# A change to a kernel

A Trainium2 kernel in Tile. Each change is traced through the code before it is run; then its result is given, and at the end why.

## The inputs

From the reference program:

~~~python
D_MODEL = 1024
BATCH = 1
SEQ = 256
DEPTH = 1
DEC_BATCH = 1
DEC_SEQ = 512
PAST_LEN = 128
RW = D_MODEL // 2
RN = 64
RH = RW // RN
DECAY_LORA = 64
AAA_LORA = 64
GATE_LORA = 160
GN_EPS = 64e-5
GW = D_MODEL - RW
GH = 4
GV = GW // GH
GK = GV // 2
GK_LORA = 16
GATE_NORM = 16.0
CHUNK = 64
GLA_EPS = 1e-5
R_COLS = 3 * RW + 2 * DECAY_LORA + 2 * AAA_LORA + GATE_LORA
G_COLS = 2 * GH * GK + GH * GV + GK_LORA + GH * GV
N_IN = R_COLS + G_COLS
N_MEM = 256
X_HEADS = 4
X_HD = D_MODEL // X_HEADS
D_FF = 4 * D_MODEL
NORM_EPS = 1e-6
kernel_name = 'hymba_rwkv7_gla_sandwich_encoder'
~~~

The reference program's inputs, by name, type and shape:

~~~text
x_prompt: float32 [1, 256, 1024]
x_sample: float32 [1, 512, 1024]
mem_prompt: float32 [1, 256, 1024]
mem_sample: float32 [1, 256, 1024]
g_mix_pre: float32 [1, 1024]
w_in: float32 [1, 1024, 3504]
mu_prev: float32 [1, 1952]
mu_next: float32 [1, 1952]
w0_f: float32 [1, 512]
w2_f: float32 [1, 64, 512]
w0_b: float32 [1, 512]
w2_b: float32 [1, 64, 512]
a0_f: float32 [1, 512]
a2_f: float32 [1, 64, 512]
a0_b: float32 [1, 512]
a2_b: float32 [1, 64, 512]
g2: float32 [1, 160, 512]
k_k: float32 [1, 512]
k_a: float32 [1, 512]
r_k: float32 [1, 8, 64]
lnx_w: float32 [1, 512]
lnx_b: float32 [1, 512]
gk2_f: float32 [1, 16, 256]
gkb_f: float32 [1, 256]
gk2_b: float32 [1, 16, 256]
gkb_b: float32 [1, 256]
gla_norm_w: float32 [1, 128]
w_out: float32 [1, 1024, 1024]
g_mix_post: float32 [1, 1024]
g_x_pre: float32 [1, 1024]
g_mem: float32 [1, 1024]
wq_x: float32 [1, 1024, 1024]
wkv_x: float32 [1, 1024, 2048]
wo_x: float32 [1, 1024, 1024]
g_x_post: float32 [1, 1024]
g_ffn_pre: float32 [1, 1024]
w_ff1: float32 [1, 1024, 4096]
w_ff2: float32 [1, 4096, 1024]
g_ffn_post: float32 [1, 1024]
~~~

## The kernel

This version passes the check below. Parts that the changes do not touch are left out, as marked.

~~~python
from contextlib import ExitStack
import concourse.bass as bass
import concourse.tile as tile
from concourse import mybir
from concourse.masks import make_identity
from concourse._compat import with_exitstack
F32 = mybir.dt.float32
F32R = mybir.dt.float32r
AF = mybir.ActivationFunctionType
ALU = mybir.AluOpType
PSUM = bass.MemoryType.PSUM
DRAM = bass.MemoryType.DRAM
PE = mybir.EngineType.PE
P = 128
D = 1024
KD = 8
T = 768
SEQS = ((0, 512), (512, 256))
NCH = 12
# ... lines 20 to 22 left out
WBUFS = 4
# ... lines 24 to 27 left out
def kernel_body(ctx: ExitStack, tc: tile.TileContext, I, y_prompt, y_sample):
# ... lines 29 to 33 left out
    def dma(out, in_):
        return nc.sync.dma_start(out=out, in_=in_)
# ... lines 36 to 41 left out
                reason="psum group order",
            )
        return ins
    x_in = (I["x_sample"][0], I["x_prompt"][0])
    y_out = (y_sample[0], y_prompt[0])
    def x_rows(i):
        return x_in[0][i * P:(i + 1) * P, :] if i < 4 else x_in[1][(i - 4) * P:(i - 3) * P, :]
    def y_rows(i):
        return y_out[0][i * P:(i + 1) * P, :] if i < 4 else y_out[1][(i - 4) * P:(i - 3) * P, :]
# ... lines 51 to 57 stand in the diff
        return ps.tile([P, 512], F32, tag="d", bufs=2, name=name)
    def psm(name):
        return ps.tile([P, 512], F32, tag="m", bufs=2, name=name)
    def psc(name):
        return ps.tile([P, 512], F32, tag="c", bufs=3, name=name)
    def psn(name):
        return ps.tile([P, 512], F32, tag="n", bufs=1, name=name)
    turn = [0]
    def pst(name):
        turn[0] += 1
        return (psc, psn)[turn[0] % 2](name)
    psy = psc
    hT_hi = hp.tile([P, KD, T], F32R, tag="hh", name="hT_hi")
    hT_lo = hp.tile([P, KD, T], F32R, tag="hl", name="hT_lo")
    rk_cm = tc.tile_pool(name="rk", bufs=1, reuse_waits="tile")
    rk = rk_cm.__enter__()
    lp_cm = tc.tile_pool(name="lp", bufs=1, reuse_waits="tile")
    lp = lp_cm.__enter__()
    ident = cp.tile([P, P], F32, name="ident")
    make_identity(nc, ident)
# ... lines 78 to 89 left out
    def tri_mask(name, cmps):
        m = cp.tile([P, 2, 64], F32, name=name)
        pool.memset(m, 1.0)
        for d, step in enumerate((1, -1)):
# ... lines 94 to 97 left out
    def bc(ap, n):
        return ap.unsqueeze(1).broadcast_to([ap.shape[0], n, ap.shape[1]])
    def fl(ap):
        return ap.rearrange("p a b -> p (a b)")
    def bl(ap, n):
        return ap.unsqueeze(2).broadcast_to([ap.shape[0], ap.shape[1], n])
    HS = (slice(0, 64), slice(64, 128))
# ... lines 105 to 109 left out
    def split(hi, lo, src, lo_eng=None):
        if lo_eng is pool:
            pool.tensor_copy(out=hi, in_=src)
        else:
            act.activation(out=hi, in_=src, func=AF.Copy)
        (lo_eng or pool).tensor_tensor(out=lo, in0=src, in1=hi, op=ALU.subtract)
    nraw = [0]
    def load_split(src, hi, lo, lo_eng=None):
        for c0 in range(0, src.shape[-1], 256):
            cs = slice(c0, min(c0 + 256, src.shape[-1]))
            with tc.high_priority():
                raw = wp.tile([P, 256], F32, tag=("wr", "wh", "wl")[nraw[0] % 3], bufs=WBUFS, name="raw")[:, 0:cs.stop - c0]
                nraw[0] += 1
                dma(raw, src[:, cs])
                split(hi[:, cs], lo[:, cs], raw, lo_eng)
    def load_split2(src, hi, lo, lo_eng=None):
        for c0 in range(0, src.shape[-1], 512):
            cs = slice(c0, min(c0 + 512, src.shape[-1]))
            with tc.high_priority():
                raw = lo[:, cs].bitcast(F32)
                dma(raw, src[:, cs])
                split(hi[:, cs], lo[:, cs], raw, lo_eng)
    def rstd_of(sp, src, eps, n, tag, junk=None):
        if junk is None:
            junk = sp.tile([P, n], F32, tag=tag + "j", bufs=1, name="junk")
        ss = sp.tile([P, 1], F32, tag=tag + "s", bufs=4, name="ss")
        act.activation(out=junk, in_=src, func=AF.Square, accum_out=ss)
        ms = sp.tile([P, 1], F32, tag=tag + "m", bufs=4, name="ms")
        pool.tensor_scalar(out=ms, in0=ss, scalar1=1.0 / n, scalar2=eps, op0=ALU.mult, op1=ALU.add)
        rs = sp.tile([P, 1], F32, tag=tag + "r", bufs=4, name="rs")
        pool.tensor_tensor(out=rs, in0=ms, in1=neg_half, op=ALU.pow)
        return rs
    def gain_row(sp, name, tag="grow"):
        g = sp.tile([P, D], F32, tag=tag, bufs=1, name="grow")
        dma(g, I[name].broadcast_to([P, D]))
        return g
    def pre_norm(sp, xt, tag, g, xn=None, junk=None):
        rs = rstd_of(sp, xt, 1e-6, D, tag, junk)
        if xn is None:
            xn = sp.tile([P, D], F32, tag=tag + "xn", bufs=2, name="xn")
        dve.scalar_tensor_tensor(out=xn, in0=xt, scalar=rs, in1=g, op0=ALU.mult, op1=ALU.mult)
        return xn
    def half_to_channels(xn, half, i, hi, lo, psf=psm):
        ts_ = slice(i * P, (i + 1) * P)
        k0 = half * 4
        pt = psf("ptr")
        blocks = [x[:, k:k + P] for x in xn for k in range(0, x.shape[-1], P)]
        for k, b in enumerate(blocks):
            pe.transpose(out=pt[:, k * P:(k + 1) * P], in_=b, identity=ident)
        pt = pt.rearrange("p (k x) -> p k x", k=4)
        act.activation(out=hi[:, k0:k0 + 4, ts_], in_=pt, func=AF.Copy)
        dve.tensor_tensor(out=lo[:, k0:k0 + 4, ts_], in0=pt, in1=hi[:, k0:k0 + 4, ts_], op=ALU.subtract)
    def to_channels(xn, i, hi, lo):
        for half in range(2):
            half_to_channels([xn[:, half * 512:half * 512 + 512]], half, i, hi, lo)
    def load_block(parts, m, kd=KD, tag="w", kg=2, bufs=WBUFS, raw_bufs=WBUFS, pool_=None):
        sp = pool_ or wp
        res = []
        for k0 in range(0, kd, kg):
            with tc.high_priority():
                raw = sp.tile([P, kg, m], F32, tag=tag + "r", bufs=raw_bufs, name="wraw")
                for src, c0 in parts:
                    dma(raw[:, :, c0:c0 + src.shape[-1]], src[k0 * P:(k0 + kg) * P, :].rearrange("(k p) c -> p k c", p=P))
                hi = sp.tile([P, kg, m], F32R, tag=tag + "h", bufs=bufs, name="whi")
                lo = sp.tile([P, kg, m], F32R, tag=tag + "l", bufs=bufs, name="wlo")
                split(hi, lo, raw)
                res += [(hi[:, k, :], lo[:, k, :]) for k in range(kg)]
        return res
    def load_into(parts, m, hi, lo):
        his, los = ([t[:, k, :] for t in ts for k in range(t.shape[1])] for ts in (hi, lo))
        n = hi[0].shape[1]
        for k0 in range(0, KD, 2):
            raw = wp.tile([P, 2, m], F32, tag=("wr", "wh", "wl")[nraw[0] % 3], bufs=WBUFS, name="wraw")
# ... lines 183 to 188 left out
    def mm3(out, pairs):
        n = 3 * len(pairs)
        i = 0
        for (ah, al), (bh, bl) in pairs:
            for a, b in ((ah, bh), (ah, bl), (al, bh)):
                pe.matmul(out=out, lhsT=a, rhs=b, start=(i == 0), stop=(i == n - 1))
                i += 1
    def channels_product(w, m, hi, lo, seqs=SEQS, wc0=0):
        res = []
        for c0, n in seqs:
            pd = psd("pd")
            mm3(pd[0:m, 0:n], [((wh[:, wc0:wc0 + m], wl[:, wc0:wc0 + m]),
                                (hi[:, k, c0:c0 + n], lo[:, k, c0:c0 + n])) for k, (wh, wl) in enumerate(w)])
            res.append((c0, n, pd))
        return res
# ... lines 204 to 214 left out
        xts[i] = lp.tile([P, D], F32, tag="lo", bufs=6, name=f"xt{i}")
# ... lines 216 to 218 left out
    def small_load(i):
# ... lines 220 to 229 left out
        small_w.append((w, m, lp.tile([m, T], F32, name=f"small{i}")))
# ... lines 231 to 233 left out
    rows = lp.tile([P, P], F32, name="rows")
# ... lines 235 to 247 left out
    def shift_evac(res, mu, dst, m=P):
        for c0, n, pd in res:
# ... lines 250 to 257 left out
    with tc.high_priority(offset=9000):
# ... lines 259 to 276 left out
    g_mix = lp.tile([P, D], F32, tag="grow", name="g_mix")
# ... lines 278 to 285 left out
    def small_part(i, part):
        w, m, st = small_w[i]
        c0 = (512, 0, 256)[part]
        pd = small_ps[i][:, c0:c0 + 256] if part else psn("pd")[:, 0:256]
# ... lines 290 to 326 left out
    gz = dp.tile([4, P, T], F32, name="gz")
# ... lines 328 to 344 left out
    def to_places(dst, src, d):
        src = src.rearrange("p (q c) x -> p q (c x)", c=2) if len(src.shape) == 3 else             src.rearrange("p (q c) h x -> p q (c h x)", c=2)
# ... lines 347 to 353 left out
    def rk_(tag, shape=None):
        return rk.tile(shape or [P, T], F32, tag=tag, name=tag)
    def rkv_block(p, i, dst):
        c0, mu = ((512, 4), (0, 0), (1024, 8))[i]
# ... lines 358 to 378 left out
        c0 = (1952, 2208, 2992, 2464)[g] + i * P
        w = load_block([(w_cols(c0, P), 0)], P)
        ot = hp.tile([P, T], F32, tag="gd", bufs=2, name="gd")
        for c, n, pd in channels_product(w, P, hT_hi, hT_lo):
# ... lines 383 to 388 left out
    if True:
# ... lines 390 to 403 left out
        def halves(name, t, lo_eng=None):
            hi = lp.tile(list(t.shape), F32R, name=f"{name}_hi")
            lo = lp.tile(list(t.shape), F32R, name=f"{name}_lo")
# ... lines 407 to 421 left out
        with tc.high_priority(offset=3000):
            for p in range(4):
                cs = slice(p * P, (p + 1) * P)
                for kind in (0, 2):
                    ots = [lp.tile([P, T], F32, tag="lo", bufs=6, name="lo_t") for _ in range(2)]
# ... lines 427 to 437 left out
                ots = [lp.tile([P, T], F32, tag="lo", bufs=6, name="lo_t") for _ in range(2)]
# ... lines 439 to 464 left out
    mp_cm = tc.tile_pool(name="mp", bufs=1, reuse_waits="tile")
# ... lines 466 to 471 left out
        tdz.append(mp.tile([P, NCH, 32], F32, name=f"tdz{d}"))
# ... lines 473 to 480 left out
    def pt_(tag, bufs=1):
        return mp.tile([P, T], F32, tag=tag, bufs=bufs, name=tag)
    def v3(ap, lo=0, hi=P):
        return ap[lo:hi, :].rearrange("p (c t) -> p c t", t=64)
    def head_sums(src, fn, psf=psn, seqs=SEQS):
        for c0, n in seqs:
# ... lines 487 to 506 left out
        kd = st["kds"] if d == 0 else wc
# ... lines 508 to 528 left out
        for c0, n in ((0, 8), (8, 4)):
# ... lines 530 to 598 left out
        st = dict(p=p, k=k_)
        with tc.high_priority(offset=2000):
# ... lines 601 to 604 left out
        with tc.high_priority(offset=2000):
            inverses(sts[p])
    def joined(p):
        with tc.high_priority(offset=6000):
# ... lines 609 to 650 left out
    with tc.tile_pool(name="gp", bufs=1, reuse_waits="tile") as gp:
# ... lines 652 to 656 left out
        def gla_head(h):
            qs, ks, z, vn = (slot_(4 * (h % 2) + i) for i in range(4))
# ... lines 659 to 691 left out
            at = ks.rearrange("p (c x t) -> p c x t", x=2, t=64)
# ... lines 693 to 719 left out
            for c0, n in ((0, 4), (8, 2)):
                for par in range(2):
                    pt = psm("gds").rearrange("p (c e) -> p c e", e=P)
                    cs = [c0 + par + 2 * i for i in range(n)]
                    rs = slice(par * 64, par * 64 + 64)
# ... lines 725 to 733 left out
            for c0, n in SEQS:
                po = psy("go")
                prev = None
                for c in range(0, n, P):
                    for j in range(2):
                        cc, tk = (c0 + c) // 64 + j, slice(c0 + c + 64 * j, c0 + c + 64 * j + 64)
# ... lines 740 to 782 left out
    mq1_cm = tc.tile_pool(name="mq1", bufs=1, reuse_waits="tile")
# ... lines 784 to 820 left out
    def step(st, x, j, pc):
        (xv, a_, bkt, rbk, tp), sl, us = at_step(x, j)
        first = x != 1 and j == 0
# ... lines 824 to 827 left out
        for i, u in enumerate(us):
            for h, hs in enumerate(HS):
                rs = HS[1 - h] if first else slice(0, P)
# ... lines 831 to 845 left out
        if nxt:
# ... lines 847 to 849 left out
            t1 = mq1.tile([P, 2, 64], F32, tag="t1", bufs=3, name="t1")
# ... lines 851 to 875 left out
    def finish(st, seqs=SEQS, tiles=None, mixed=None):
# ... lines 877 to 880 left out
        cs = slice(a, b)
        head_sums(pa, lambda c0, n, pt: dve.scalar_tensor_tensor(
            out=pa[:, c0:c0 + n], in0=pt[:, 0:n], scalar=-1.0 / 64, in1=pa[:, c0:c0 + n], op0=ALU.mult, op1=ALU.add), psm, seqs)
        act.activation(out=pb[:, cs], in_=pa[:, cs], func=AF.Square)
        head_sums(pb, lambda c0, n, pt: act.activation(
            out=pb[:, c0:c0 + n], in_=pt[:, 0:n], func=AF.Ln, bias=eps_gn, scale=1.0 / 64), psm, seqs)
        act.activation(out=pb[:, cs], in_=pb[:, cs], func=AF.Exp, scale=-0.5)
        dve.scalar_tensor_tensor(out=pa[:, cs], in0=pa[:, cs], scalar=cvc("lnx_w", p), in1=pb[:, cs], op0=ALU.mult, op1=ALU.mult)
        dma(bon[:, cs], bond[p][:, cs])
        dve.scalar_tensor_tensor(out=pa[:, cs], in0=bon[:, cs], scalar=cvc("lnx_b", p), in1=pa[:, cs], op0=ALU.add, op1=ALU.add)
        dma(gt[:, cs], lora[p, 4][:, cs])
        dve.tensor_tensor(out=pa[:, cs], in0=pa[:, cs], in1=gt[:, cs], op=ALU.mult)
        if mixed:
            split(mixed[0][:, cs], mixed[1][:, cs], pa[:, cs], dve)
        else:
            dma(mixd[p], pa)
    def memory():
        hi, lo = (mq2.tile([P, KD, 512], F32R, name=n) for n in ("mem_hi", "mem_lo"))
        res = [(hi[:, k, :], lo[:, k, :]) for k in range(KD)]
        for k in range(KD):
            load_split(memd[k], *res[k])
        return res
    def memory_block(mem, b):
        w = load_block([(wkv[:, b * P:(b + 1) * P], 0)], P)
        pd, prev = psd("pd"), None
        for k, (wh, wl) in enumerate(w):
            for i, (x, y) in enumerate(((wh, mem[k][0]), (wh, mem[k][1]), (wl, mem[k][0]))):
                for c0 in (0, 256):
                    prev = order_after(pe.matmul(
                        out=pd[:, c0:c0 + 256], lhsT=x, rhs=y[:, c0:c0 + 256],
                        start=(k + i + c0 == 0), stop=(k + i + c0 == KD + 257)), prev)
        if b >= KD:
            ot = mq2.tile([P, 512], F32, tag="mo", bufs=1, name="mo")
            with tc.high_priority():
                act.activation(out=ot, in_=pd, func=AF.Copy)
            pd = psd("kvt")
            for j in range(4):
                pe.transpose(out=pd[:, j * P:(j + 1) * P], in_=ot[:, j * P:(j + 1) * P], identity=ident)
        ot = mq2.tile([P, 512], F32, tag="mo", bufs=1, name="mo")
        with tc.high_priority():
            act.activation(out=ot, in_=pd, func=AF.Copy)
        if b < KD:
            dma(kvk[b], ot)
        else:
            dma(kvv[:, :, (b - KD) * P:(b - KD + 1) * P].rearrange("j p e -> p j e"),
# ... lines 926 to 929 left out
    def prods(p, gs):
        if 0 <= p < 4:
            with tc.high_priority(offset=3000):
                for g in gs:
                    products(sts[p], g)
    def stage(q):
        jobs = []
        if q:
            jobs.append((sts[q - 1], 1))
        if q < 4:
            sts[q]["ya"] = yas[q % 3]
            jobs += [(sts[q], 0), (sts[q], 2)]
        pcs = [psc("rec") for _ in jobs]
        for j in range(4):
            with tc.high_priority(offset=4000):
                for (st, x), pc in zip(jobs, pcs):
# ... lines 946 to 954 left out
    hp_cm.__exit__(None, None, None)
    mq2_cm = tc.tile_pool(name="mq2", bufs=1, reuse_waits="tile")
    mq2 = mq2_cm.__enter__()
# ... lines 958 to 967 left out
    with tc.high_priority(offset=2000):
        finish(sts[0])
    joined(3)
    for q in (2, 3):
        stage(q)
        with tc.high_priority(offset=2000):
# ... lines 974 to 979 left out
    planes += [mp.tile([P, T], F32R, tag=t, bufs=4 if t == "lsb" else n, name="mix_" + t)
               for t, n in (("wa", 1), ("wb", 1), ("wc", 1), ("r", 1), ("kds", 1), ("kk", 2), ("px", 1), ("tt0", 1), ("tt1", 1),
                            ("lsb", 2)) for _ in range(n)]
    mix = {k: (planes[2 * i], planes[2 * i + 1]) for i, k in enumerate(order)}
    mo = [mp.tile([P, T], F32, tag="lsb", bufs=4, name="mo") for _ in range(2)]
    tiles = (mq2.tile([P, T], F32, tag="fb", name="fb"), *mo)
    with tc.high_priority(offset=2000):
        finish(sts[3], SEQS[1:], tiles, mix[3])
    stage(4)
# ... lines 989 to 995 stand in the diff
    planes = []
    for n in ("snf", "sqf"):
        t = mp.tile([P, 2, 512], F32R, tag=n, name="w_" + n)
        planes += [t[:, 0, :], t[:, 1, :]]
    for g in (0, 4, 1, 5):
        t = mq1.tile([P, 5, 512], F32R, tag=f"pl{g}", name=f"w_pl{g}")
        planes += [t[:, i, :] for i in range(5)]
    planes += [mq1.tile([P, 512], F32R, tag="bkg", bufs=3, name="w_bkg") for _ in range(3)]
# ... lines 1004 to 1006 left out
    for i, k in enumerate(order):
        pl = planes[4 * i:4 * i + 4]
        wt[k] = pl[0:2], pl[2:4]
        for half in range(2):
            load_split(I["w_out"][0][k * P:(k + 1) * P, half * 512:half * 512 + 512], wt[k][0][half], wt[k][1][half],
                       lo_eng=dve)
    x1d = dp.tile([T, D], F32, name="x1d")
    x2d = dp.tile([T, D], F32, name="x2d")
    def load_half(sp, w, c0, kd=KD, kg=2, bufs=4):
        return load_block([(w[:, c0:c0 + 512], 0)], 512, kd=kd, tag="W", kg=kg, bufs=bufs, raw_bufs=2, pool_=sp)
    def tokens_product(w, hi, lo, i, kd=KD):
        pd = psd("pd")
        ts_ = slice(i * P, (i + 1) * P)
        mm3(pd, [((hi[:, k, ts_], lo[:, k, ts_]), w[k]) for k in range(kd)])
        return pd
    CS = (slice(0, 512), slice(512, D))
    def rstd(sp, ss):
        ms = sp.tile([P, 1], F32, tag="ms2", bufs=2, name="ms2")
        pool.tensor_scalar(out=ms, in0=ss[:, 0:1], scalar1=ss[:, 1:2], scalar2=1e-6, op0=ALU.add, op1=ALU.add)
# ... lines 1026 to 1038 stand in the diff
        hl = hp.tile([P, KD, T], F32R, tag="hl", name="hT_lo")
        for i in range(6):
            ts_ = slice(i * P, (i + 1) * P)
            res, mo, xn = rows()
            for r_, cs in zip(res, CS):
                dma(r_, res_rows(i)[:, cs])
            ss = sp.tile([P, 2], F32, tag="ss2", bufs=2, name="ss2")
            for half in range(2):
                pd = (psd, psy)[i % 2]("po")
                mm3(pd, [((h[k][0][:, ts_], h[k][1][:, ts_]), (wt[k][0][half], wt[k][1][half])) for k in wt])
                with tc.high_priority():
                    act.activation(out=mo[half], in_=pd, func=AF.Square, scale=1.0 / 32, accum_out=ss[:, half:half + 1])
                    dve.tensor_tensor(out=mo[half], in0=pd, in1=g[:, CS[half]], op=ALU.mult)
            with tc.high_priority():
                rs = rstd(sp, ss)
                ss = sp.tile([P, 2], F32, tag="ss3", bufs=2, name="ss3")
                for half, cs in enumerate(CS):
                    dve.scalar_tensor_tensor(out=res[half], in0=mo[half], scalar=rs, in1=res[half], op0=ALU.mult, op1=ALU.add)
                    dma(xd[ts_, cs], res[half])
                    act.activation(out=mo[half], in_=res[half], func=AF.Square, scale=1.0 / 32, accum_out=ss[:, half:half + 1])
                rs = rstd(sp, ss)
                for half, cs in enumerate(CS):
                    w = 512 // len(xn[half])
                    for j, x in enumerate(xn[half]):
                        qs = slice(j * w, j * w + w)
                        dve.scalar_tensor_tensor(out=x, in0=res[half][:, qs], scalar=rs, in1=gp[:, cs][:, qs],
                                                 op0=ALU.mult, op1=ALU.mult)
                    half_to_channels(xn[half], half, i, hh, hl)
        return hh, hl
    g_post = mp.tile([P, D], F32, tag="sxf", name="g_post")
    dma(g_post, I["g_mix_post"].broadcast_to([P, D]))
    with tc.tile_pool(name="op1", bufs=1, reuse_waits="tile") as op1:
        g_pre = gain_row(op1, "g_x_pre")
        xn = [[op1.tile([P, 512], F32, name="xn")], [t[:, 512:T] for t in mo]]
        mo = [t[:, 0:512] for t in mo]
        def rows():
            return ((rk.tile([P, T], F32, tag="k", name="res0")[:, 0:512], mq1.tile([P, T], F32, tag="ya0", name="res1")[:, 0:512]), mo, xn)
        hT_hi, hT_lo = out_projection(op1, wt, mix, x_rows, rows, g_post, x1d, g_pre)
    mq1_cm.__exit__(None, None, None)
    mp_cm.__exit__(None, None, None)
    rk_cm.__exit__(None, None, None)
    wq = I["wq_x"][0]
    with tc.tile_pool(name="ao", bufs=1, reuse_waits="tile") as ao:
        oh = ao.tile([P, KD, T], F32R, name="oh")
        ol = ao.tile([P, KD, T], F32R, name="ol")
        ap_cm = tc.tile_pool(name="ap", bufs=2, reuse_waits="tile")
        ap = ap_cm.__enter__()
        def queries(h):
            qh = ap.tile([P, 2, T], F32R, tag="qh", name="qh")
            ql = ap.tile([P, 2, T], F32R, tag="ql", name="ql")
            for b in range(2):
                w = load_block([(wq[:, (2 * h + b) * P:(2 * h + b + 1) * P], 0)], P)
                for c0, n, pd in channels_product(w, P, hT_hi, hT_lo):
                    with tc.high_priority():
                        act.activation(out=qh[:, b, c0:c0 + n], in_=pd[:, 0:n], func=AF.Copy)
                        dve.tensor_tensor(out=ql[:, b, c0:c0 + n], in0=pd[:, 0:n], in1=qh[:, b, c0:c0 + n], op=ALU.subtract)
            return qh, ql
        ahead_q = queries(0)
        wo = {}
        for h in range(4):
            (kh, kl), (vh, vl) = [[ap.tile([P] + sh, F32R, tag=t + x, bufs=1, name=t + x) for x in "hl"]
                                  for t, sh in (("k", [2, 512]), ("v", [4, 256]))]
            for i in range(4):
                raw = ap.tile([P, 512], F32, tag="kvr", bufs=2, name="kvr")
                if i < 2:
                    dma(raw, kvk[2 * h + i])
                    split(kh[:, i, :], kl[:, i, :], raw)
                else:
                    raw = raw.rearrange("p (j e) -> p j e", e=256)
                    js = slice(2 * i - 4, 2 * i - 2)
                    dma(raw, kvv[js, :, h * 256:(h + 1) * 256].rearrange("j p e -> p j e"))
                    split(vh[:, js, :], vl[:, js, :], raw)
# ... lines 1111 to 1117 stand in the diff
                for i in range(c0 // P, (c0 + n) // P):
                    tk = slice(i * P, (i + 1) * P)
                    pm = pst("xs")
                    mm3(pm[:, 0:256], [((qh[:, b, tk], ql[:, b, tk]), (kh[:, b, ms], kl[:, b, ms])) for b in range(2)])
                    mx = ap.tile([P, 1], F32, tag="mx", bufs=4, name="mx")
                    dve.tensor_reduce(out=mx, in_=pm[:, 0:256], axis=mybir.AxisListType.X, op=ALU.max)
                    nm = ap.tile([P, 1], F32, tag="nm", bufs=4, name="nm")
                    pool.tensor_scalar(out=nm, in0=mx, scalar1=-X_SCALE, scalar2=None, op0=ALU.mult)
                    pr = ap.tile([P, 256], F32, tag="pr", bufs=6, name="pr")
                    sm = ap.tile([P, 1], F32, tag="sm", bufs=4, name="sm")
                    act.activation(out=pr, in_=pm[:, 0:256], func=AF.Exp, scale=X_SCALE, bias=nm, accum_out=sm)
# ... lines 1129 to 1131 left out
                    pts.append(pr)
                th = ap.tile([P, 2, 512], F32R, tag="th", bufs=1, name="th")
                tl = ap.tile([P, 2, 512], F32R, tag="tl", bufs=1, name="tl")
                for m in range(2):
                    pt = psm("xt")
                    for j, pr in enumerate(pts):
                        pe.transpose(out=pt[:, j * P:(j + 1) * P], in_=pr[:, m * P:(m + 1) * P], identity=ident)
                    act.activation(out=th[:, m, 0:n], in_=pt[:, 0:n], func=AF.Copy)
                    dve.tensor_tensor(out=tl[:, m, 0:n], in0=pt[:, 0:n], in1=th[:, m, 0:n], op=ALU.subtract)
                for e in range(2):
                    es = slice(e * P, (e + 1) * P)
                    pm = psy("xo")
                    mm3(pm[:, 0:n], [((vh[:, 2 * s_ + m, es], vl[:, 2 * s_ + m, es]), (th[:, m, 0:n], tl[:, m, 0:n]))
                                     for m in range(2)])
                    act.activation(out=oh[:, 2 * h + e, c0:c0 + n], in_=pm[:, 0:n], func=AF.Copy)
# ... lines 1147 to 1199 stand in the diff
    'gk2_f', 'gkb_f', 'gk2_b', 'gkb_b', 'gla_norm_w', 'w_out', 'g_mix_post', 'g_x_pre', 'g_mem',
    'wq_x', 'wkv_x', 'wo_x', 'g_x_post', 'g_ffn_pre', 'w_ff1', 'w_ff2', 'g_ffn_post',
]
_OUTS = [(1, 256, 1024), (1, 512, 1024)]
def kernel(**inputs):
    import numpy as np
    import concourse.bacc as bacc
    from concourse.bass_utils import run_bass_kernel_spmd
    nc = bacc.Bacc("TRN2", target_bir_lowering=False, num_devices=1)
    arrays, aps = {}, {}
    for name in _INS:
        a = np.ascontiguousarray(inputs[name])
        arrays[f"in_{name}_dram"] = a
        aps[name] = nc.dram_tensor(f"in_{name}_dram", a.shape, mybir.dt.from_np(a.dtype), kind="ExternalInput").ap()
    outs = [nc.dram_tensor(f"out_{i}_dram", shape, F32, kind="ExternalOutput").ap() for i, shape in enumerate(_OUTS)]
# ... lines 1215 to 1218 left out
~~~

## The check

Each version is built for the chip and then run in the instruction-level simulator with its race detector on. The run must end, and the outputs must be finite and agree with the reference within bounds. A version can fail by a data race, a semaphore race, a deadlock, NaN or inf, wrong values, a read of memory that it has not written, or a refusal by the build. The simulator fills memory that was never written with NaN and refuses most reads of bytes that still belong to an earlier tile. Tile gives a tile its slot at its first write; tiles of one tag take their slots in the order in which the code first writes them, while other ready work may be reordered; a deadlock over slots is found when the kernel is built. The race detector takes semaphore waits and drains, with what follows from them, as order. Queue order serves between TensorE's matmuls and transposes, except in the row-tile case below; on another engine it does not order a compute instruction's write after an earlier compute instruction's read, whatever the distance. It also counts as data races, when nothing orders them, two engines on one PSUM bank and 32-partition quadrant, reads included; two matmuls from different row tiles of one tiling mode into one bank and quadrant; and two Pool instructions in which different Q7 cores both read or both write the same 16 partitions, the cores being counted from each operand's start partition. A wait on an engine's compute instruction covers its earlier compute instructions. Most reads of SBUF or PSUM bytes last written under another tensor's name are refused, padding included.

## Change 1, to the kernel above

~~~diff
--- before.py
+++ after.py
@@ -51,7 +51,8 @@
     cp = ctx.enter_context(tc.tile_pool(name="cp", bufs=1, reuse_waits="tile"))
     hp_cm = tc.tile_pool(name="hp", bufs=1, side="right", reuse_waits="tile")
     hp = hp_cm.__enter__()
-    wp = ctx.enter_context(tc.tile_pool(name="wp", bufs=2, reuse_waits="tile"))
+    wp_cm = tc.tile_pool(name="wp", bufs=2, reuse_waits="tile")
+    wp = wp_cm.__enter__()
     dp = ctx.enter_context(tc.tile_pool(name="dp", bufs=1, space=DRAM))
     ps = ctx.enter_context(tc.tile_pool(name="ps", bufs=1, space=PSUM))
     def psd(name):
@@ -989,7 +990,8 @@
     with tc.high_priority(offset=4000):
         finish(sts[3], SEQS[:1], tiles, mix[3])
     mq2_cm.__exit__(None, None, None)
-    hp = ctx.enter_context(tc.tile_pool(name="hp2", bufs=1, side="right", reuse_waits="tile"))
+    hp_cm = tc.tile_pool(name="hp2", bufs=1, side="right", reuse_waits="tile")
+    hp = hp_cm.__enter__()
     for k in order:
         if k != 3:
             load_split(mixd[k], *mix[k], lo_eng=pool)
@@ -1026,13 +1028,12 @@
         rs = sp.tile([P, 1], F32, tag="rs2", bufs=2, name="rs2")
         pool.tensor_tensor(out=rs, in0=ms, in1=neg_half, op=ALU.pow)
         return rs
-    def load_rows(sp, w, ks):
+    def load_rows(sp, w, half, ks):
         res = {}
         for k in ks:
-            hi = sp.tile([P, D], F32R, name=f"W_hi{k}")
-            lo = sp.tile([P, D], F32R, name=f"W_lo{k}")
-            load_split(w[k * P:(k + 1) * P, :], hi, lo)
-            res[k] = (hi[:, 0:512], hi[:, 512:D]), (lo[:, 0:512], lo[:, 512:D])
+            hi, lo = (sp.tile([P, 512], F32R, name=f"W_{x}{k}{half}") for x in ("hi", "lo"))
+            load_split(w[k * P:(k + 1) * P, CS[half]], hi, lo)
+            res[k] = hi, lo
         return res
     def out_projection(sp, wt, h, res_rows, rows, g, xd, gp):
         hh = hp.tile([P, KD, T], F32R, tag="hh", name="hT_hi")
@@ -1111,7 +1112,7 @@
             qh, ql = ahead_q
             if h < 3:
                 ahead_q = queries(h + 1)
-                wo.update(load_rows(ao, I["wo_x"][0], range(2 * h, min(2 * h + 2, 4))))
+                wo.update(load_rows(ao, I["wo_x"][0], 0, range(3 * h, min(3 * h + 3, KD))))
             for s_, (c0, n) in enumerate(SEQS):
                 ms = slice(s_ * 256, s_ * 256 + 256)
                 pts = []
@@ -1147,53 +1148,288 @@
                     dve.tensor_tensor(out=ol[:, 2 * h + e, c0:c0 + n], in0=pm[:, 0:n], in1=oh[:, 2 * h + e, c0:c0 + n],
                                       op=ALU.subtract)
         ap_cm.__exit__(None, None, None)
+        hp_cm.__exit__(None, None, None)
+        hb_cm = tc.tile_pool(name="hb", bufs=1, side="right", reuse_waits="tile")
+        hb = hb_cm.__enter__()
+        blk = [[[hb.tile([P, 4, 384], F32R, name=f"h{x}{j}{l}") for x in "hl"] for l in range(2)] for j in range(2)]
         with tc.tile_pool(name="op2", bufs=1, reuse_waits="tile") as op2:
-            wo.update(load_rows(op2, I["wo_x"][0], range(4, KD)))
-            g_post, g_pre = gain_row(op2, "g_x_post"), gain_row(op2, "g_ffn_pre", "gpre")
-            def rows():
-                ts = [op2.tile([P, D], F32, tag=t, bufs=2, name=t) for t in ("res", "mo")]
-                res, mo = [(t[:, 0:512], t[:, 512:D]) for t in ts]
-                return res, mo, [[m] for m in mo]
-            hT_hi, hT_lo = out_projection(op2, wo, [(oh[:, k, :], ol[:, k, :]) for k in range(KD)],
-                                          lambda i: x1d[i * P:(i + 1) * P, :], rows, g_post, x2d, g_pre)
-    with tc.tile_pool(name="fp", bufs=1, reuse_waits="tile") as fp:
-        acc = fp.tile([P, 6, D], F32, name="acc")
-        g = gain_row(fp, "g_ffn_post")
-        for f in range(8):
-            uh = fp.tile([P, 4, T], F32R, tag="uh", bufs=2, name="uh")
-            ul = fp.tile([P, 4, T], F32R, tag="ul", bufs=2, name="ul")
-            for b in range(4):
-                w = load_block([(I["w_ff1"][0][:, (4 * f + b) * P:(4 * f + b + 1) * P], 0)], P)
-                for c0, n, pd in channels_product(w, P, hT_hi, hT_lo):
-                    rl = fp.tile([P, 512], F32, tag="rl", bufs=2, name="rl")
-                    act.activation(out=rl[:, 0:n], in_=pd[:, 0:n], func=AF.Relu)
-                    act.activation(out=uh[:, b, c0:c0 + n], in_=rl[:, 0:n], func=AF.Square)
-                    dve.tensor_tensor(out=rl[:, 0:n], in0=rl[:, 0:n], in1=rl[:, 0:n], op=ALU.mult)
-                    pool.tensor_tensor(out=ul[:, b, c0:c0 + n], in0=rl[:, 0:n], in1=uh[:, b, c0:c0 + n], op=ALU.subtract)
-            ws = [load_half(fp, I["w_ff2"][0][f * 512:(f + 1) * 512, :], half * 512, kd=4) for half in range(2)]
-            for half, i in ((h, i) for h in range(2) for i in range(6)) if f < 7 else ((h, i) for i in range(6) for h in range(2)):
-                if f == 7 and not half:
-                    ss = fp.tile([P, 2], F32, tag="ss2", bufs=2, name="ss2")
-                    res = fp.tile([P, D], F32, tag="res", bufs=2, name="res")
+            wo2 = load_rows(op2, I["wo_x"][0], 1, range(KD))
+            def gain_half(name, half, tag):
+                g_ = op2.tile([P, 512], F32, tag=tag, name="ghalf")
+                dma(g_, I[name][:, CS[half]].broadcast_to([P, 512]))
+                return g_
+            g_post = [gain_half("g_x_post", 0, "gA"), gain_half("g_x_post", 1, "gB")]
+            g_pre = [gain_half("g_ffn_pre", 0, "gC")]
+            mo0, sums = [], []
+            for i in range(6):
+                ts_ = slice(i * P, (i + 1) * P)
+                pd = (psd, psy)[i % 2]("po")
+                mm3(pd, [((oh[:, k, ts_], ol[:, k, ts_]), wo[k]) for k in range(KD)])
+                ss = op2.tile([P, 2], F32, tag="ss2", bufs=6, name="ss2")
+                mo = op2.tile([P, 512], F32, tag="mo0", bufs=6, name="mo0")
+                with tc.high_priority():
+                    act.activation(out=mo, in_=pd, func=AF.Square, scale=1.0 / 32, accum_out=ss[:, 0:1])
+                    dve.tensor_tensor(out=mo, in0=pd, in1=g_post[0], op=ALU.mult)
+                mo0.append(mo)
+                sums.append(ss)
+            g_pre.append(gain_half("g_ffn_pre", 1, "gA"))
+            for i in range(6):
+                ts_ = slice(i * P, (i + 1) * P)
+                res = op2.tile([P, D], F32, tag="res", bufs=2, name="res")
+                dma(res, x1d[ts_, :])
+                mo = mo0[i], op2.tile([P, 512], F32, tag="mo1", bufs=2, name="mo1")
+                pd = (psd, psy)[i % 2]("po")
+                mm3(pd, [((oh[:, k, ts_], ol[:, k, ts_]), wo2[k]) for k in range(KD)])
+                ss = sums[i]
+                with tc.high_priority():
+                    act.activation(out=mo[1], in_=pd, func=AF.Square, scale=1.0 / 32, accum_out=ss[:, 1:2])
+                    dve.tensor_tensor(out=mo[1], in0=pd, in1=g_post[1], op=ALU.mult)
+                    rs = rstd(op2, ss)
+                    ss = op2.tile([P, 2], F32, tag="ss3", bufs=2, name="ss3")
+                    for half, cs in enumerate(CS):
+                        dve.scalar_tensor_tensor(out=res[:, cs], in0=mo[half], scalar=rs, in1=res[:, cs], op0=ALU.mult, op1=ALU.add)
+                        dma(x2d[ts_, cs], res[:, cs])
+                        act.activation(out=mo[half], in_=res[:, cs], func=AF.Square, scale=1.0 / 32, accum_out=ss[:, half:half + 1])
+                    rs = rstd(op2, ss)
+                    for half, cs in enumerate(CS):
+                        dve.scalar_tensor_tensor(out=mo[half], in0=res[:, cs], scalar=rs, in1=g_pre[half],
+                                                 op0=ALU.mult, op1=ALU.mult)
+                        pt = psm("ptr")
+                        for k in range(4):
+                            pe.transpose(out=pt[:, k * P:(k + 1) * P], in_=mo[half][:, k * P:(k + 1) * P], identity=ident)
+                        pt = pt.rearrange("p (k x) -> p k x", k=4)
+                        hi, lo = (x[:, :, i % 3 * P:i % 3 * P + P] for x in blk[half][i // 3])
+                        act.activation(out=hi, in_=pt, func=AF.Copy)
+                        dve.tensor_tensor(out=lo, in0=pt, in1=hi, op=ALU.subtract)
+    wp_cm.__exit__(None, None, None)
+    LEFT = ("12", "11", "s1", "s2", "s4", "s3", "22")
+    RIGHT = ("21", "11", "t1", "t2", "22", "t3", "t4")
+    ud = dp.tile([8, 7, P, T], F32, name="ud")
+    with tc.tile_pool(name="f1", bufs=1, reuse_waits="tile") as f1, tc.tile_pool(name="fw", bufs=1, reuse_waits="tile") as fw:
+        def sub(out, a, b):
+            dve.tensor_tensor(out=out, in0=a, in1=b, op=ALU.subtract)
+        def stage_tile(tag, name):
+            return f1.tile([P, 2, 384], F32, tag="u" + tag, name=name)
+        class Weights:
+            count = 0
+            def __init__(self, layer, f):
+                self.layer, self.f, self.t = layer, f, {}
+            def raw(self, ij):
+                t = fw.tile([P, 1024], F32, tag=f"w{ij}{self.f % 2}", name=f"w{ij}")
+                i, j = int(ij[0]) - 1, int(ij[1]) - 1
+                if self.layer == 1:
+                    src = I["w_ff1"][0][j * 512:j * 512 + 512, self.f * 512 + i * 256:self.f * 512 + i * 256 + 256]
+                else:
+                    src = I["w_ff2"][0][self.f * 512 + i * 256:self.f * 512 + i * 256 + 256, j * 512:j * 512 + 512]
+                dma(t.rearrange("p (k c) -> p k c", c=src.shape[1]), src.rearrange("(k p) c -> p k c", p=P))
+                self.t[ij] = t
+            def temp(self, name):
+                self.t[name] = fw.tile([P, 1024], F32, tag="w" + ("s1" if name in ("s1", "t3") else "s2"), name="w" + name)
+                return self.t[name]
+            def get(self, name):
+                t = self.t
+                if self.layer == 1:
+                    if name == "s1":
+                        dve.tensor_tensor(out=self.temp("s1"), in0=t["21"], in1=t["22"], op=ALU.add)
+                    elif name == "s2":
+                        sub(self.temp("s2"), t["s1"], t["11"])
+                    elif name == "s4":
+                        sub(t["12"], t["12"], t["s2"])
+                        t["s4"] = t["12"]
+                    elif name == "s3":
+                        sub(t["21"], t["11"], t["21"])
+                        t["s3"] = t["21"]
+                else:
+                    if name == "t1":
+                        sub(self.temp("t3"), t["22"], t["12"])
+                        sub(t["12"], t["12"], t["11"])
+                        t["t1"] = t["12"]
+                    elif name == "t2":
+                        sub(self.temp("t2"), t["22"], t["t1"])
+                    elif name == "t4":
+                        sub(t["21"], t["21"], t["t2"])
+                        t["t4"] = t["21"]
+                n = Weights.count % 4
+                Weights.count += 1
+                hi, lo = (fw.tile([P, 1024], F32R, tag=f"w{x}{n}", name=f"w{x}") for x in "hl")
+                split(hi, lo, t[name])
+                c = 256 if self.layer == 1 else 512
+                return [x.rearrange("p (k c) -> p k c", c=c) for x in (hi, lo)]
+        def accumulate(out, pairs, first, last):
+            n = 3 * len(pairs)
+            i = 0
+            for (ah, al), (bh, bl) in pairs:
+                for a, b in ((ah, bh), (ah, bl), (al, bh)):
+                    pe.matmul(out=out, lhsT=a, rhs=b, start=first and i == 0, stop=last and i == n - 1,
+                              skip_group_check=True)
+                    i += 1
+        bank = [0, 0]
+        def psx(name):
+            bank[0] += 1
+            return (psn, psc, psc, psc)[bank[0] % 4](name)
+        def psz(name, n=4):
+            bank[1] += 1
+            return (psd, psm, psd, psm, psn)[bank[1] % n](name)
+        weights = {}
+        for f in range(2):
+            weights[f] = Weights(1, f)
+        for f, ij in ((0, "12"), (0, "11")):
+            weights[f].raw(ij)
+        jobs = [(0, 0), (0, 1), (1, 0), (1, 1)] + [(f, n) for f in (0, 1) for n in range(2, 7)]
+        jobs += [(f, n) for f in range(2, 8) for n in range(7)]
+        ready = {}
+        def prepare(f, n):
+            w = weights.setdefault(f, Weights(1, f))
+            for ij in {0: ("12", "11"), 1: ("21", "22")}.get(n, ()):
+                if ij not in w.t:
+                    w.raw(ij)
+            ready[f, n] = w.get(LEFT[n])
+        for job in jobs[:3]:
+            prepare(*job)
+        h = {"11": blk[0][0], "21": blk[1][0], "22": blk[1][1], "t1": blk[0][1]}
+        for t in ("t2", "t3", "t4"):
+            h[t] = [f1.tile([P, 4, 384], F32R, tag=t + x, name=t + x) for x in "hl"]
+        fl32 = {}
+        for q in range(2):
+            ks = slice(2 * q, 2 * q + 2)
+            for ij, (j, l) in {"12": (0, 1), "11": (0, 0), "22": (1, 1), "21": (1, 0)}.items():
+                fl32[ij, q] = stage_tile({"12": "a", "11": "b", "22": "c", "21": "d"}[ij] + str(q), "hsum")
+        def both(q, ij, j, l):
+            ks = slice(2 * q, 2 * q + 2)
+            dve.tensor_tensor(out=fl32[ij, q], in0=blk[j][l][0][:, ks, :], in1=blk[j][l][1][:, ks, :], op=ALU.add)
+        def halves_of(t, q, src, lo_eng):
+            ks = slice(2 * q, 2 * q + 2)
+            split(h[t][0][:, ks, :], h[t][1][:, ks, :], src, lo_eng)
+        for q in range(2):
+            both(q, "11", 0, 0)
+        for q in range(2):
+            both(q, "12", 0, 1)
+            sub(fl32["11", q], fl32["12", q], fl32["11", q])
+            halves_of("t1", q, fl32["11", q], dve)
+        for q in range(2):
+            both(q, "22", 1, 1)
+            sub(fl32["12", q], fl32["22", q], fl32["12", q])
+            sub(fl32["22", q], fl32["22", q], fl32["11", q])
+            halves_of("t2", q, fl32["22", q], dve)
+        for q in range(2):
+            halves_of("t3", q, fl32["12", q], dve)
+            both(q, "21", 1, 0)
+            sub(fl32["21", q], fl32["21", q], fl32["22", q])
+            halves_of("t4", q, fl32["21", q], dve)
+        state = {}
+        for at, (f, n) in enumerate(jobs):
+            if at + 3 < len(jobs):
+                prepare(*jobs[at + 3])
+            wh, wl = ready.pop((f, n))
+            bh, bl = h[RIGHT[n]]
+            st = state.setdefault(f, {})
+            for ct in range(2):
+                if n == 1:
+                    st["x", ct] = psx("fx")
+                if n in (0, 2):
+                    st["z", ct] = psz("fz")
+                pd = st["z" if n in (0, 2, 4) else "x", ct][:, 0:384]
+                cs = slice(ct * P, ct * P + P)
+                accumulate(pd, [((wh[:, k, cs], wl[:, k, cs]), (bh[:, k, :], bl[:, k, :])) for k in range(4)],
+                           n < 3, n in (0, 4, 6))
+                with tc.high_priority():
+                    if n in (0, 2, 3):
+                        if ct == 0:
+                            st[n] = stage_tile("k" + "0 12"[n], "keep")
+                        act.activation(out=st[n][:, ct, :], in_=pd, func=AF.Copy)
+                    elif n == 6:
+                        if ct == 0:
+                            st["21"] = stage_tile("d0", "u21")
+                        act.activation(out=st["21"][:, ct, :], in_=pd, func=AF.Relu)
+                    else:
+                        ij, tag, other = {1: ("11", ("a0", "e0")[f % 2], 0), 4: ("12", "b0", 3), 5: ("22", "c0", 2)}[n]
+                        if ct == 0:
+                            st[ij] = stage_tile(tag, "u" + ij)
+                        dve.tensor_tensor(out=st[ij][:, ct, :], in0=pd, in1=st[other][:, ct, :], op=ALU.add)
+            if n in (1, 4, 5):
+                u = st[{1: "11", 4: "12", 5: "22"}[n]]
+                act.activation(out=u, in_=u, func=AF.Relu)
+                act.activation(out=u, in_=u, func=AF.Square)
+            if n == 1:
+                dma(ud[f, 1], fl(u))
+            elif n == 5:
+                dma(ud[f, 6], fl(u))
+                s1, s2 = stage_tile("a1", "us1"), stage_tile("b1", "us2")
+                pool.tensor_tensor(out=s1, in0=st["12"], in1=u, op=ALU.add)
+                dma(ud[f, 2], fl(s1))
+                sub(s2, s1, st["11"])
+                dma(ud[f, 3], fl(s2))
+                sub(st["12"], st["11"], st["12"])
+                dma(ud[f, 5], fl(st["12"]))
+                st["s2"] = s2
+            elif n == 6:
+                u = st["21"]
+                act.activation(out=u, in_=u, func=AF.Square)
+                dma(ud[f, 0], fl(u))
+                s4 = stage_tile("c1", "us4")
+                sub(s4, u, st["s2"])
+                dma(ud[f, 4], fl(s4))
+        hb_cm.__exit__(None, None, None)
+        with tc.tile_pool(name="us", bufs=1, side="right", reuse_waits="tile") as us:
+            acc = [f1.tile([P, D], F32, tag=t, name="acc") for t in ("t2h", "t2l", "t3h", "t3l", "t4h", "t4l")]
+            g = us.tile([P, D], F32, name="grow")
+            jobs = [(c, n, s_) for c in range(4) for n in range(7) for s_ in (2 * c, 2 * c + 1)]
+            weights = {}
+            def prepare2(c, n, s_):
+                w = weights.setdefault(s_, Weights(2, s_))
+                for ij in {0: ("21", "11"), 1: ("12", "22")}.get(n, ()):
+                    w.raw(ij)
+                u = us.tile([P, T], F32, tag="ur", bufs=3, name="ur")
+                dma(u, ud[s_, n])
+                uh, ul = (us.tile([P, T], F32R, tag="u" + x, bufs=4, name="u" + x) for x in "hl")
+                split(uh, ul, u, lo_eng=None)
+                ready[s_, n] = [x.rearrange("p (k t) -> p k t", k=2) for x in (uh, ul)], w.get(RIGHT[n])
+            TO = ((0, 0, True), (0, 0, False), (3, 1, True), (0, 1, True), (0, 1, False), (3, 1, False), (3, 0, True))
+            sums = {}
+            def final(i, half):
+                o = acc[i][:, CS[half]]
+                if i not in sums:
+                    res = us.tile([P, D], F32, tag="res", bufs=2, name="res")
                     dma(res, x2d[i * P:(i + 1) * P, :])
-                pd = tokens_product(ws[half], uh, ul, i, kd=4)
-                o = acc[:, i, half * 512:half * 512 + 512]
-                if f == 0:
-                    act.activation(out=o, in_=pd, func=AF.Copy)
-                else:
-                    dve.tensor_tensor(out=o, in0=pd, in1=o, op=ALU.add)
-                if f == 7:
-                    with tc.high_priority():
-                        junk = fp.tile([P, 512], F32, tag="junk", bufs=1, name="junk")
-                        act.activation(out=junk, in_=o, func=AF.Square, scale=1.0 / 32, accum_out=ss[:, half:half + 1])
-                        dve.tensor_tensor(out=o, in0=o, in1=g[:, CS[half]], op=ALU.mult)
-                if f == 7 and half:
-                    with tc.high_priority():
-                        rs = rstd(fp, ss)
-                        for cs in CS:
-                            dve.scalar_tensor_tensor(out=res[:, cs], in0=acc[:, i, cs], scalar=rs, in1=res[:, cs],
-                                                     op0=ALU.mult, op1=ALU.add)
-                            dma(y_rows(i)[:, cs], res[:, cs])
+                    sums[i] = us.tile([P, 2], F32, tag="ss2", bufs=6, name="ss2"), res
+                ss, res = sums[i]
+                junk = us.tile([P, 512], F32, tag="junk", name="junk")
+                act.activation(out=junk, in_=o, func=AF.Square, scale=1.0 / 32, accum_out=ss[:, half:half + 1])
+                dve.tensor_tensor(out=o, in0=o, in1=g[:, CS[half]], op=ALU.mult)
+                if half == (1 if i < 3 else 0):
+                    rs = rstd(us, ss)
+                    for cs in CS:
+                        dve.scalar_tensor_tensor(out=res[:, cs], in0=acc[i][:, cs], scalar=rs, in1=res[:, cs],
+                                                 op0=ALU.mult, op1=ALU.add)
+                        dma(y_rows(i)[:, cs], res[:, cs])
+            for job in jobs[:3]:
+                prepare2(*job)
+            dma(g, I["g_ffn_post"].broadcast_to([P, D]))
+            banks = {}
+            for at, (c, n, s_) in enumerate(jobs):
+                if at + 3 < len(jobs):
+                    prepare2(*jobs[at + 3])
+                (uh, ul), (wh, wl) = ready.pop((s_, n))
+                for t in range(3):
+                    if s_ % 2 == 0 and n == 1:
+                        banks["x", t] = psc("gx")
+                    if s_ % 2 == 0 and n in (0, 2):
+                        banks["z", t] = psz("gz", 5)
+                    pd = banks["z" if n in (0, 2, 4) else "x", t]
+                    tk = slice(t * P, t * P + P)
+                    accumulate(pd, [((uh[:, k, tk], ul[:, k, tk]), (wh[:, k, :], wl[:, k, :])) for k in range(2)],
+                               n < 3 and s_ % 2 == 0, n in (0, 4, 6) and s_ % 2 == 1)
+                    if s_ % 2:
+                        i, half, new = TO[n]
+                        i += t
+                        o = acc[i][:, CS[half]]
+                        with tc.high_priority():
+                            if c == 0 and new:
+                                act.activation(out=o, in_=pd, func=AF.Copy)
+                            else:
+                                dve.tensor_tensor(out=o, in0=pd, in1=o, op=ALU.add)
+                            if c == 3 and n in (1, 4, 5, 6):
+                                final(i, half)
 _INS = [
     'x_prompt', 'x_sample', 'mem_prompt', 'mem_sample', 'g_mix_pre', 'w_in', 'mu_prev', 'mu_next',
     'w0_f', 'w2_f', 'w0_b', 'w2_b', 'a0_f', 'a2_f', 'a0_b', 'a2_b', 'g2', 'k_k', 'k_a', 'r_k', 'lnx_w', 'lnx_b',
~~~

### Trace

1. Hunks, in order.
   - `wp` becomes a hand-closed pool.
   - `hp2` becomes hand-closed, on the right side.
   - `load_rows` loads one 512-column half per call, as `W_{x}{k}{half}`.
   - The head loop loads half 0 of `wo` into `ao`, over `range(3 * h, min(3 * h + 3, KD))`.
   - The second out-projection is written out, producing `blk` in pool `hb` (right).
   - The FFN becomes seven-product (Winograd) work through pools `f1`, `fw`, `us`, DRAM tile `ud`, and PSUM tags d, m, c, n.

2. Pool order. `hp_cm.__exit__` precedes opening `hb` on the same side. `hb_cm.__exit__` precedes `us` on the right. `wp_cm.__exit__` follows the `op2` and `ao` blocks, and `mq1`, `mp` and `rk` are closed earlier. The close of `lp` stands in lines left out. The `hp` used inside `out_projection` is the rebound variable, live at its one remaining call.

3. Weights of wo. The trips h=0,1,2 give k 0–2, 3–5, 6–7, so all eight keys exist before `wo[k] for k in range(KD)`. Each is a plain (hi, lo), as `mm3` wants. `load_split` cuts 512 columns into two pieces of 256. Every tile name is distinct.

4. Space in the `op2` phase.
   - `ao`: 49152 + 8·2·2048 = 81920.
   - `op2`: wo2 32768, gains 6144, mo0 12288, res 8192, mo1 4096 = 63488, plus a few small columns.
   - `hb`: 8·6144 = 49152.
   - `wp`, taking 1 KiB for each of 12 slots: 12288.
   - The sum is 206848 of about 212992, leaving roughly 6 KiB for `cp`, whose other tiles are mostly in lines left out. The total cannot be formed; it is a residual risk. The reuse of tag `gA` fits a budget that was counted.

5. Space in the FFN. `f1`: six t tiles 36864 plus twelve stage tags of 3072 = 73728. `fw`: raws 32768, temps 8192, hi/lo 32768 = 73728. With `hb` that is 196608. `us` is 4096 + 9216 + 24576 + 8192 + 2048 = 48128, under the 49152 it replaces. `acc` of 4096 fits in the 6144-byte tags. It fits unless `cp` exceeds about 16 KiB.

6. The op2 loops. `ss[:, 0:1]` is written in the first loop and `ss[:, 1:2]` in the second, both before `rstd(op2, ss)`. `mo0` has 6 slots for 6 tiles. The second `gA` tile is first written after all six reads of `g_post[0]`. `blk[half][i // 3]` at columns `i % 3 * P` covers 0–383 in each of the four places, so every block is wholly written.

7. Right operands in layer 1. t1 = b12−b11 is written into `fl32["11"]`, then split over `blk[0][1]` after `both(q, "12", 0, 1)` has read the same `ks`. t3 = b22−b12, t2 = b22−t1, t4 = b21−t2. Each source is read before it is overwritten. n=0 and n=1 use `blk[1][0]` and `blk[0][0]`, both untouched.

8. Left operands. s1 = a21+a22, s2 = s1−a11, s4 = a12−s2 in place (12 was split at n=0), s3 = a11−a21 in place after s1 read 21. Job order finishes f=0 n=2..6 before f=1, so the single `ws1` and `ws2` slots suffice there.

9. Layer 1 sums. z(n=0)=P2, kept. x(n=1)=P1, +P2 = c11. z(n=2)=P5, kept. x(n=3)=P1+P6, kept. z(n=4)=P5+P3, plus kept 3 = c12. x(n=5) adds P7, plus kept 2 = c22. x(n=6) adds a22·t4, c21; t4's sign makes the addition right. `start` fires at n<3 only, each on a bank of its own. The Trainium skill's PSUM page allows a synchronised read in the middle of a group; Tile orders accesses to the same tile.

10. Banks. The x tiles of f=0 take c, c; those of f=1 take c, n. That is three c slots and one n, exactly the four live together. z rotates over m, d and never index 4 with n=4. Tag `a0`/`e0` alternates by f, so both `11` tiles can live together.

11. ud. Rows: 0=u21, 1=u11, 2=u12+u22, 3=s2, 4=u21−s2, 5=u11−u12, 6=u22. As the transpose these are a12, a11, s1, s2, s4, s3, a22, which is `LEFT`. All seven rows are written for each f before layer 2 reads them, and `ud` is a tracked tile.

12. Layer 2 destinations. `TO` gives C11=n0+n1, C22=n2+n5, C12=n3+n4, C21=n6; the first write at c=0 is a copy in every case. x is read only at odd s_, after both halves have accumulated.

13. Does the temp slot deadlock in layer 2? Jobs alternate s_=0 and 1, and t3(s0), t3(s1) both use `ws1` with one slot. t3(s1) is written at job 5, while t3(s0) is last read by the split of job 10. In code order the release comes after the waiter. What job 10's weight split needs: t3(s0), and `wh2`/`wl2`, freed by job 6's matmuls. Job 6 needs t2(s0), its own weight and u tiles, and the x bank, last touched by job 3; neither the weights nor the matmuls of job 5. The u slots may fill with jobs 5, 7, 8, 9, but the weight split does not need one. So no cycle, provided ready work overtakes, as Tile allows.

14. Same for `ws2`: t2(s1) at job 7 waits for `sub(t["21"], t["21"], t["t2"])` of job 12, which writes an existing tile in place and needs only t2(s0) and job 0's split. It can run early, so this is acyclic too. Tag order within `ws1` and `ws2` is kept.

15. `res` in `final`: bufs=2, but at c=3, n=1 three are asked for (i=0,1,2). res(2) waits for res(0), released after n=4 of i=0, which needs only u and weight loads. Those other transfers can be scheduled ahead of the blocked one. i=3..5 behave alike between n=5 and n=6. `rstd` runs at half 1 for i<3 and half 0 otherwise, each the later half.

16. Layer 2 PSUM: x is three c banks. z takes three of the five d, d, m, m, n tiles at a time, and the earlier three are evacuated at job 1 before the next need. No slot is held in a ring.

17. Operand rules: Pool touches SBUF only (`s1`, split lows, rstd); each Vector op has at most one PSUM input; matmuls are F32R on both sides, 384 or 512 columns, within one bank.

18. Weighing. No certain fault stands. The riskiest access is t3(s1) in the one `ws1` slot; it is closed by the split of t3(s0) resting only on job 6's slot. Then comes `op2` space, with `cp` unseen. The forecast is a pass, with slot deadlock the leading alternative and no space after it.

Verdict before the run: it passes the check (chance of passing: 69 in 100).

### Result

The version passed the check.

## Why change 1 passed

A near version deadlocked:

~~~text
DeadlockException: Deadlock detected!
Tile w21_12506 (needed by I-12507, InstDMACopy from kernel.py::35) is waiting for a slot of tag 'w210' of pool 'fw' (bufs=1); all of that tag's slots are held by w21_12014.
Tile w12_12727 (needed by I-12728, InstDMACopy from kernel.py::35) is waiting for a slot of tag 'w121' of pool 'fw' (bufs=1); all of that tag's slots are held by w12_12022.
Tile w21_12764 (needed by I-12765, InstDMACopy from kernel.py::35) is waiting for a slot of tag 'w211' of pool 'fw' (bufs=1); all of that tag's slots are held by w21_12076.
[cut]
~~~

From that version to this one:

~~~diff
--- before.py
+++ after.py
@@ -1264,8 +1264,11 @@
                               skip_group_check=True)
                     i += 1
-        bank = [0]
-        def psz(name):
+        bank = [0, 0]
+        def psx(name):
             bank[0] += 1
-            return (psd, psm, psd, psm, psn)[bank[0] % 5](name)
+            return (psn, psc, psc, psc)[bank[0] % 4](name)
+        def psz(name, n=4):
+            bank[1] += 1
+            return (psd, psm, psd, psm, psn)[bank[1] % n](name)
         weights = {}
         for f in range(2):
@@ -1323,5 +1326,5 @@
             for ct in range(2):
                 if n == 1:
-                    st["x", ct] = psc("fx")
+                    st["x", ct] = psx("fx")
                 if n in (0, 2):
                     st["z", ct] = psz("fz")
@@ -1340,5 +1343,5 @@
                         act.activation(out=st["21"][:, ct, :], in_=pd, func=AF.Relu)
                     else:
-                        ij, tag, other = {1: ("11", "a0", 0), 4: ("12", "b0", 3), 5: ("22", "c0", 2)}[n]
+                        ij, tag, other = {1: ("11", ("a0", "e0")[f % 2], 0), 4: ("12", "b0", 3), 5: ("22", "c0", 2)}[n]
                         if ct == 0:
                             st[ij] = stage_tile(tag, "u" + ij)
@@ -1412,5 +1415,5 @@
                         banks["x", t] = psc("gx")
                     if s_ % 2 == 0 and n in (0, 2):
-                        banks["z", t] = psz("gz")
+                        banks["z", t] = psz("gz", 5)
                     pd = banks["z" if n in (0, 2, 4) else "x", t]
                     tk = slice(t * P, t * P + P)
~~~

Layer 1 could most easily have hung at job (1, 1). Jobs (0, 1) and (1, 1) open x tiles of two row blocks each, and an x tile lives until n=6, so four are live together.

The near version drew all four from `psc`, with `bufs=3`. The fourth, in (1, 1) at ct=1, waits for a tile of f=0, which needs (0, 5) and (0, 6). The weights of (0, 5) are the eighth prepared, so `n = Weights.count % 4` gives slot 3. That slot is held by (1, 1), the fourth prepared, until its ct=1 matmuls are done, and the ring is closed.

The message shows the knock-on effect. `LEFT[5]` is `"s3"`, kept in `t["21"]`, so an unfinished (0, 5) likely keeps w21_12014 in `w210`, and f=2's w21_12506 waits. The `w121` and `w211` lines fit f=1's s4 and s3. The printed part does not name the PSUM pair.

In this version `return (psn, psc, psc, psc)[bank[0] % 4](name)` gives c, c, c, n to each pair of blocks. `psz` with `n=4` leaves `psn` out of layer 1's z rotation. The rule is from the code: three slots cannot hold four live tiles whose release waits on the fourth.

On a chip. No chip run of this version is shown, and a pass in the simulator leaves that open.

The trace in hindsight. Step 10 decided it: it counted four live x tiles against three c slots and one n. It did not tie them to the four weight slots, so the ring that a fourth `psc` tile would close was not drawn, and step 18 ranked the layer 2 `ws1` slot as riskiest instead. The result settles the doubts of steps 2, 4 and 5, where the close of `lp` (step 2) and the size of `cp` (steps 4 and 5) rest on left-out lines, and the slot orders argued in steps 13 to 16: the build found space and no ring.

To carry over. When a job order interleaves two blocks whose accumulators stay open, count the accumulators live together against their tag's slots, then check whether the work that frees one needs a rotating weight slot held by the job still waiting.
